# A change to a kernel

A Trainium2 kernel in Tile. Each change is traced through the code before it is run; then its result is given, and at the end why.

## The inputs

From the reference program:

~~~python
D_MODEL = 1024
BATCH = 1
SEQ = 1024
DEPTH = 1
DEC_BATCH = 1
DEC_SEQ = 64
PAST_LEN = 512
CHUNK = 64
N_META = 16
HEAD_DIM = 64
D_ATT = D_MODEL // 2
D_CONV = D_MODEL - D_ATT
N_HEADS = D_ATT // HEAD_DIM
N_KV = 2
GROUP = N_HEADS // N_KV
KV_DIM = N_KV * HEAD_DIM
WINDOW = 128
BAND_CHUNKS = -(-WINDOW // CHUNK) + 1
CONV_W = 31
RMS_EPS = 1e-6
LN_EPS = 1e-5
ATTN_SCALE = HEAD_DIM ** -0.5
SPLIT_IDX = [D_ATT, D_ATT + KV_DIM, D_ATT + 2 * KV_DIM, 2 * D_ATT + 2 * KV_DIM,
             2 * D_ATT + 2 * KV_DIM + 2 * D_CONV]
D_IN = 2 * D_ATT + 2 * KV_DIM + 3 * D_CONV
kernel_name = "hymba_swa_sink_conformer_conv_stream_step"
_drawn_inputs = setup_inputs
def setup_inputs(seed: int = 0) -> dict:
    key = jax.random.key(seed)
    ks = jax.random.split(key, 18)
    rows = min(WINDOW, PAST_LEN)
    f32 = jnp.float32
    nrm = lambda k, shp: jax.random.normal(k, shp, f32)
    return {
        "x_prompt": nrm(ks[0], (BATCH, SEQ, D_MODEL)),
        "x_sample": nrm(ks[1], (DEC_BATCH, DEC_SEQ, D_MODEL)),
        "cache_k": nrm(ks[2], (DEPTH, DEC_BATCH, rows, N_KV, HEAD_DIM)),
        "cache_v": nrm(ks[3], (DEPTH, DEC_BATCH, rows, N_KV, HEAD_DIM)),
        "state_conv": 0.5 * nrm(ks[4], (DEPTH, DEC_BATCH, CONV_W - 1, D_CONV)),
        "meta_tokens": nrm(ks[5], (N_META, D_MODEL)),
        "g_pre": 1.0 + 0.05 * nrm(ks[6], (DEPTH, D_MODEL)),
        "w_in": nrm(ks[7], (DEPTH, D_MODEL, D_IN)) * D_MODEL ** -0.5,
        "sinks": 0.5 * nrm(ks[8], (DEPTH, N_HEADS)),
        "g_att": 1.0 + 0.05 * nrm(ks[9], (DEPTH, D_ATT)),
        "conv_w": nrm(ks[10], (DEPTH, CONV_W, D_CONV)) * CONV_W ** -0.5,
        "ln_g": 1.0 + 0.05 * nrm(ks[11], (DEPTH, D_CONV)),
        "ln_b": 0.02 * nrm(ks[12], (DEPTH, D_CONV)),
        "w_pw": nrm(ks[13], (DEPTH, D_CONV, D_CONV)) * D_CONV ** -0.5,
        "g_conv": 1.0 + 0.05 * nrm(ks[14], (DEPTH, D_CONV)),
        "w_out": nrm(ks[15], (DEPTH, D_ATT + D_CONV, D_MODEL)) * (D_ATT + D_CONV) ** -0.5,
        "g_post": 1.0 + 0.05 * nrm(ks[16], (DEPTH, D_MODEL)),
    }
def setup_inputs(seed=0):
    import zlib
    import numpy as np
    out = dict(_drawn_inputs(seed))
    spreads = {}
    factors = {'sinks': 8.0, 'ln_b': 5.586}
    for name, (base, spread) in spreads.items():
        noise = np.random.default_rng([zlib.crc32(name.encode()), seed]).standard_normal(out[name].shape)
        drawn = base * np.exp(spread * noise) if base else spread * noise
        out[name] = __import__('jax').numpy.asarray(drawn.astype(out[name].dtype))
    for name, factor in factors.items():
        out[name] = (out[name] * factor).astype(out[name].dtype)
    return out
~~~

## The kernel

This version passes the check below.

~~~python
from contextlib import ExitStack, contextmanager
import numpy as np
import concourse.bass as bass
import concourse.tile as tile
from concourse import mybir
from concourse.masks import make_identity
from concourse._compat import with_exitstack
F32 = mybir.dt.float32
F32R = mybir.dt.float32r
AF = mybir.ActivationFunctionType
ALU = mybir.AluOpType
P = 128
D = 1024
SEQ = 1024
DEC = 64
META = 16
NTOK = SEQ + DEC + META
NQ = SEQ + DEC
KT = D // P
HD = 64
NH = 8
W = 31
LEFT = W - 1
UW = LEFT + SEQ + LEFT + DEC
HW = UW - LEFT
SOFF = SEQ + LEFT
CH = ((0, 384), (384, 768), (768, NTOK))
LNC = ((0, 280), (280, 560), (560, 840), (840, HW))
LNR = ((0, 256), (256, 512), (512, 768), (768, HW))
NCHUNK = SEQ // HD
NKEY = 192 + META + 1
RMS_EPS = 1e-6
LN_EPS = 1e-5
QT, AT, BT, GAT, GBT = 0, 4, 8, 12, 16
KM, VM = 20, 21
PW = 22
WORDER = [AT, BT, AT + 1, BT + 1, KM, AT + 2, BT + 2, VM, AT + 3, BT + 3] + [
    QT, QT + 1, QT + 2, QT + 3, GBT, GBT + 1, GBT + 2, GAT, GBT + 3, GAT + 1, GAT + 2, GAT + 3, PW, PW + 1]
@with_exitstack
def layer_kernel(ctx: ExitStack, tc: tile.TileContext, x, x_fm, w_in, w_pw, w_out, vec, g_post,
                 bias_in, cache_kT, cache_k, cache_v, stateT,
                 y_p, y_s, nk_p, nv_p, nc_p, nk_s, nv_s, nc_s):
    nc = tc.nc
    @contextmanager
    def prio(p):
        old = tc.cur_priority
        tc.cur_priority = p
        yield
        tc.cur_priority = old
    keep = tc.keep_in_program_order
    pinned = [True]
    class Engine:
        def __init__(self, engine):
            self.engine = engine
        def __getattr__(self, name):
            op = getattr(self.engine, name)
            def call(*a, **k):
                ins = op(*a, **k)
                return keep(ins) if pinned[0] else ins
            return call
    act, dve, pool = Engine(nc.scalar), Engine(nc.vector), Engine(nc.gpsimd)
    def mm(*a, **k):
        return tc.keep_in_program_order(nc.tensor.matmul(*a, **k))
    def tp(*a, **k):
        return tc.keep_in_program_order(nc.tensor.transpose(*a, **k))
    const = ctx.enter_context(tc.tile_pool(name="const", bufs=1))
    bigp = ctx.enter_context(tc.tile_pool(name="bigp", bufs=1))
    wp = ctx.enter_context(tc.tile_pool(name="wp", bufs=2))
    m4 = ctx.enter_context(tc.tile_pool(name="m4", bufs=2))
    sm = ctx.enter_context(tc.tile_pool(name="sm", bufs=2))
    psum = ctx.enter_context(tc.tile_pool(name="psum", bufs=1, space=bass.MemoryType.PSUM))
    def ps_tile(tag, bufs, name):
        return psum.tile([P, 512], F32, tag=tag, bufs=bufs, name=name)
    def chunks(ap):
        return ap.rearrange("p (c q) -> p c q", q=HD)
    def mm_ps(name):
        return ps_tile("mm", 3, name)
    def qtile(name, shape, dt=F32):
        return sm.tile(list(shape), dt, tag="qb", bufs=1, name=name)
    def slot(tag, name, shape=(P, 1152), dt=F32):
        return m4.tile(list(shape), dt, tag=tag, bufs=4 if tag == "B" else 2, name=name)
    URG = -100000
    ident = const.tile([P, P], F32, name="ident")
    make_identity(nc, ident)
    ones_m = const.tile([P, P], F32, name="ones_m")
    dve.memset(ones_m, 1.0 / 512.0)
    mhalf = const.tile([P, 1], F32, name="mhalf")
    dve.memset(mhalf, -0.5)
    zero = const.tile([P, 1], F32, name="zero")
    dve.memset(zero, 0.0)
    warm = const.tile([P, 1], F32, name="warm")
    act.activation(warm, mhalf, AF.Sigmoid)
    vt = const.tile([P, 28 + 4 * W], F32, name="vec_t")
    bias = const.tile([P, 4, NKEY], F32, name="bias")
    kwh = [[const.tile([P, NKEY + 1], F32R, name=f"kwh{i}_{g}") for g in range(2)] for i in range(2)]
    kwl = [const.tile([P, NKEY + 1], F32R, name=f"kwl{i}") for i in range(2)]
    vB = [const.tile([P, P], F32, name=f"vB{i}") for i in range(2)]
    kTb = sm.tile([P, NTOK], F32, tag="kT", bufs=1, name="kTb")
    vTb = sm.tile([P, NTOK], F32, tag="vT", bufs=1, name="vTb")
    H = const.tile([P, 4, HW], F32, name="H")
    sqc = const.tile([P, HW], F32, name="sqc")
    ra = const.tile([P, 9], F32, name="ra")
    rc = const.tile([P, 9], F32, name="rc")
    g_pre = vt[:, 0:8]
    g_ac = vt[:, 8:16]
    ln_g = vt[:, 16:20]
    ln_b = vt[:, 20:24]
    snk = vt[:, 24:28]
    def conv_w(i, j):
        return vt[:, 28 + i * W + j:29 + i * W + j]
    raws = {}
    halves = {}
    pre = {}
    def load_raw(p, parts=((0, KT),)):
        if p < len(WORDER) and (p not in raws or parts[0][0]):
            m = WORDER[p]
            src = w_in[m] if m < PW else w_pw[m - PW]
            if not parts[0][0]:
                raws[p] = wp.tile([P, KT, P], F32, tag="wraw", bufs=2, name=f"wraw{m}") if p != 2 else None
            for a, b in parts:
                if p == 2:
                    halves[a] = sm.tile([P, 4, P], F32, tag="asq", bufs=2, name=f"wraw{m}_{a}")
                    nc.sync.dma_start(halves[a], src[:, a * P:b * P].rearrange("p (k c) -> p k c", c=P))
                    continue
                nc.sync.dma_start(raws[p][:, a:b], src[:, a * P:b * P].rearrange("p (k c) -> p k c", c=P))
    def split_w(p, on_dve=False, dst=None, a=0, b=KT):
        m = WORDER[p]
        load_raw(p)
        if not a:
            pre[m] = dst or (wp.tile([P, KT, P], F32R, tag="whi", name=f"whi{m}"),
                             wp.tile([P, KT, P], F32R, tag="wlo", name=f"wlo{m}"))
        hi, lo = pre[m]
        raw, hi, lo = halves[a] if p == 2 else raws[p][:, a:b], hi[:, a:b], lo[:, a:b]
        if on_dve:
            dve.tensor_copy(hi, raw)
        else:
            act.activation(hi, raw, AF.Copy)
        pool.tensor_tensor(out=lo, in0=raw, in1=hi.bitcast(F32), op=ALU.subtract)
    def ahead(mi, n):
        p = WORDER.index(mi)
        if n == 0:
            load_raw(p + 2)
        if n == (0 if AT <= mi < BT else 2 if BT <= mi < GAT else 1):
            split_w(p + 1)
    KG = ((0, 3), (3, 6), (6, KT))
    xT = []
    xg = {}
    rbc = {}
    hoff = ((0, 0), (1344, 1344), (0, 384))
    rx = {}
    diag = {}
    Hflat = H.rearrange("p a b -> p (a b)")
    def width(n):
        return CH[n][1] - CH[n][0]
    def load_x(n, g):
        w = width(n)
        a, b = KG[g]
        if g == 0:
            xT.append(bigp.tile([P, KT, 2, w], F32R, tag=f"big{n}", name=f"xT{n}"))
        t = slot(("T", "P", "B")[g], f"x{n}_{g}") if n < 2 else (kTb, vTb, sqc)[g]
        xg[n, g] = t[:, :(b - a) * w].rearrange("p (k t) -> p k t", t=w)
        o = KT * CH[n][0]
        keep(nc.sync.dma_start(xg[n, g], x_fm[:, o + a * w:o + b * w].rearrange("p (k t) -> p k t", t=w)))
    def split_x(n, k):
        hi_x(n, k)
        lo_x(n, k)
    def hi_x(n, k):
        src = xg[n, k // 3][:, k % 3]
        hi = xT[n][:, k, 0, :]
        act.activation(hi, src, AF.Copy, scale=g_pre[:, k:k + 1])
    def lo_x(n, k):
        src = xg[n, k // 3][:, k % 3]
        hi, lo = xT[n][:, k, 0, :], xT[n][:, k, 1, :]
        dve.scalar_tensor_tensor(out=lo, in0=src, scalar=g_pre[:, k:k + 1], in1=hi.bitcast(F32),
                                 op0=ALU.mult, op1=ALU.subtract)
    def rstd_of(dst, ss, r, n):
        dve.tensor_scalar(out=ss[:r, 0:1], in0=ss[:r, 0:1], scalar1=1.0 / n, scalar2=RMS_EPS,
                                op0=ALU.mult, op1=ALU.add)
        pool.tensor_tensor(out=dst[:r], in0=ss[:r, 0:1], in1=mhalf[:r], op=ALU.pow)
    def sq_of(n, k):
        w = width(n)
        o = hoff[n][k // 4] + k * w
        return Hflat[:, o:o + w]
    def square_x(n, g):
        w = width(n)
        a, b = KG[g]
        for k0, k1 in ((a, b),) if n < 2 or g != 1 else ((a, a + 1), (a + 1, b)):
            o = hoff[n][k0 // 4]
            act.activation(Hflat[:, o + k0 * w:o + k1 * w],
                           xg[n, g][:, k0 - a:k1 - a].rearrange("p k t -> p (k t)"), AF.Square)
    def pair_x():
        pool.tensor_tensor(out=sq_of(0, 6), in0=sq_of(0, 6), in1=sq_of(0, 7), op=ALU.add)
    def sum_x(n):
        w = width(n)
        for h in (4, 2, 1):
            o = hoff[n][h // 4] + h * w
            pool.tensor_tensor(out=Hflat[:, :h * w], in0=Hflat[:, :h * w], in1=Hflat[:, o:o + h * w], op=ALU.add)
    def renorm(g):
        a, b = KG[g]
        xf = xg[0, g]
        for k in range(a, b):
            act.activation(xf[:, k - a], xf[:, k - a], AF.Copy, scale=g_pre[:, k:k + 1])
        pool.tensor_tensor(out=xf, in0=xf, in1=rbc[0].unsqueeze(1).broadcast_to([P, b - a, 384]), op=ALU.mult)
    def resplit(g):
        a, b = KG[g]
        xf = xg[0, g]
        hi, lo = xT[0][:, a:b, 0, :], xT[0][:, a:b, 1, :]
        act.activation(hi, xf, AF.Copy)
        pool.tensor_tensor(out=lo, in0=xf, in1=hi.bitcast(F32), op=ALU.subtract)
    def add_x(n, g):
        a, b = KG[g]
        if n == 0:
            b = min(b, 7)
        for k in range(max(a, 1), b):
            dve.tensor_tensor(out=sq_of(n, 0), in0=sq_of(n, 0), in1=sq_of(n, k), op=ALU.add)
    def x_tiles(n):
        w = width(n)
        return [(j, o, min(P, w - o)) for j, o in enumerate(range(0, w, P))]
    def stat_x(n):
        ps = ps_tile("pt", 2, f"xs{n}")
        r = rx[n] = sm.tile([P, 4], F32, tag="rln", bufs=2, name=f"rx{n}")
        dve.memset(r, 1.0)
        for j, o, w in x_tiles(n):
            mm(ps[:w, 2 * j:2 * j + 2], lhsT=sq_of(n, 0)[:, o:o + w], rhs=ones_m[:, 0:2], start=True, stop=True)
        for j, o, w in x_tiles(n):
            dve.tensor_scalar(out=r[:w, j:j + 1], in0=ps[:w, 2 * j:2 * j + 1], scalar1=512.0 / D,
                              scalar2=RMS_EPS, op0=ALU.mult, op1=ALU.add)
        pool.tensor_tensor(out=r[:, :3], in0=r[:, :3], in1=mhalf.broadcast_to([P, 3]), op=ALU.pow)
    def diag_x(n):
        r = rx[n]
        diag[n] = sm.tile([P, 384], F32, tag="gate", bufs=7, name=f"xd{n}")
        for j, o, w in x_tiles(n):
            dve.tensor_scalar(out=diag[n][:, o:o + w], in0=ident[:, :w], scalar1=r[:, j:j + 1],
                              scalar2=512.0, op0=ALU.mult, op1=ALU.mult)
    def bcast_x(n):
        w = width(n)
        ps = ps_tile("pt", 2, f"xr{n}")
        mm(ps[:, :w], lhsT=ones_m, rhs=diag[n][:, :w], start=True, stop=True)
        rbc[n] = ps[:, :w]
        if n == 0:
            rbc[n] = sm.tile([P, 384], F32, tag="gate", bufs=7, name="rbc")
            act.activation(rbc[n], ps[:, :w], AF.Copy)
    def scale_x(n, g):
        a, b = KG[g]
        dve.tensor_tensor(out=xg[n, g], in0=xg[n, g],
                          in1=rbc[n].unsqueeze(1).broadcast_to([P, b - a, width(n)]), op=ALU.mult)
    KS = [(k, s) for k in range(KT) for s in range(3)]
    SK = [(k, s) for k in range(KT) for s in range(2)] + [(k, 2) for k in range(KT)]
    HK = [(k, s) for k in range(KT) for s in (0, 2, 1)]
    def unit(mi, n, done, seq=None, ps=None):
        c0, c1 = CH[n]
        if mi not in (KM, VM) and not (AT <= mi < GAT):
            c1 = min(c1, NQ)
        wd = c1 - c0
        box = []
        first = seq is not None
        seq = seq or (KS if n else SK)
        def step(k, s):
            def go():
                if not box:
                    box.append(ps_tile(ps, 2, f"g{mi}_{n}") if ps else mm_ps(f"g{mi}_{n}"))
                    if not first:
                        ahead(mi, n)
                hi, lo = pre[mi]
                lw, part = ((hi, 0), (hi, 1), (lo, 0))[s]
                mm(box[0][:, :wd], lhsT=lw[:, k, :], rhs=xT[n][:, k, part, :wd],
                   start=((k, s) == seq[0]), stop=((k, s) == seq[-1]))
                if (k, s) == seq[-1]:
                    with prio(URG):
                        done(box[0], n, c0, c1)
            return go
        return [step(k, s) for k, s in seq]
    queue = []
    taps = []
    pace = [8.6, 0]
    def tick():
        if taps:
            pace[1] += 1
            if pace[1] >= pace[0]:
                pace[1] -= pace[0]
                f, j = taps.pop(0)
                f(j)
    def fill(k):
        for _ in range(min(k, len(queue))):
            queue.pop(0)()
            tick()
    def drain():
        fill(len(queue))
    def ucols(c0, c1):
        out = []
        for a, b, off in ((0, SEQ, LEFT), (SEQ, NQ, 2 * LEFT), (NQ, NTOK, LEFT - NTOK)):
            s, e = max(c0, a), min(c1, b)
            if s < e:
                out.append((s, e, s + off))
        return out
    us = {}
    late = []
    def ab_units(i, seqs=(None,) * 3, ps=None):
        out = []
        pas = {}
        def start():
            us[i] = u = slot("B", f"u{i}")
            dve.memset(u[:, 0:LEFT - META], 0.0)
            nc.sync.dma_start(u[:, LEFT + SEQ:LEFT + SEQ + LEFT], stateT[:, i, :])
        def done_a(ps, n, c0, c1):
            if n == 0:
                start()
            pas[n] = ps
        def done_b(pb, n, c0, c1):
            if n or i > 1:
                sg = new_sg(n)
                act.activation(sg[:, :c1 - c0], pb[:, :c1 - c0], AF.Sigmoid)
                glu(sg, n, c0, c1)
                return
            box = []
            def first():
                sg = new_sg(n)
                box.append(sg)
                dve.tensor_tensor(out=sg, in0=pb[:, :384], in1=rbc[0], op=ALU.mult)
                act.activation(sg, sg, AF.Sigmoid)
            def second():
                dve.tensor_tensor(out=box[0], in0=box[0], in1=rbc[0], op=ALU.mult)
                glu(box[0], n, c0, c1)
            late.extend((first, second))
        def new_sg(n):
            return sm.tile([P, 384], F32, tag="gate", bufs=7, name=f"sg{i}_{n}")
        def glu(sg, n, c0, c1):
            u = us[i]
            for s, e, o in ucols(c0, c1):
                dve.tensor_tensor(out=u[:, o:o + e - s], in0=pas[n][:, s - c0:e - c0],
                                        in1=sg[:, s - c0:e - c0], op=ALU.mult)
            if n == 2:
                conv(i)
        for n in range(3):
            out.append((unit(AT + i, n, done_a, seqs[n], None if n else ps),
                        unit(BT + i, n, done_b, seqs[n], None if n else ps)))
        return out
    def conv_outs(i):
        u = us[i]
        ps = ps_tile("pt", 2, f"uo{i}")
        tp(ps[:LEFT, 0:P], u[:, SEQ:SEQ + LEFT], ident)
        tp(ps[:LEFT, P:2 * P], u[:, UW - LEFT:UW], ident)
        so = sm.tile([P, 2 * P], F32, tag="gate", bufs=7, name=f"uso{i}")
        act.activation(so[:LEFT], ps[:LEFT, :2 * P], AF.Copy)
        nc.sync.dma_start(nc_p[:, i * P:(i + 1) * P], so[:LEFT, 0:P])
        nc.sync.dma_start(nc_s[:, i * P:(i + 1) * P], so[:LEFT, P:2 * P])
    def conv(i):
        u = us[i]
        h = H[:, i, :]
        def tap(j):
            if j == 0:
                keep(dve.tensor_scalar(out=h, in0=u[:, 0:HW], scalar1=conv_w(i, 0), scalar2=None,
                                             op0=ALU.mult))
            else:
                keep(dve.scalar_tensor_tensor(out=h, in0=u[:, j:j + HW], scalar=conv_w(i, j), in1=h,
                                                    op0=ALU.mult, op1=ALU.add))
        taps.extend([(tap, j) for j in range(W)])
    def gtile(name):
        return sm.tile([P, 384], F32, tag="gate", bufs=7, name=name)
    rln = {}
    def ln_pre(n):
        a, b = LNR[n]
        hc = H[:, :, a:b]
        t = sqc[:, a:b]
        dve.tensor_tensor(out=t, in0=hc[:, 0], in1=hc[:, 1], op=ALU.add)
        dve.tensor_tensor(out=t, in0=t, in1=hc[:, 2], op=ALU.add)
        dve.tensor_tensor(out=t, in0=t, in1=hc[:, 3], op=ALU.add)
    def ln_mean(n):
        a, b = LNR[n]
        w = b - a
        hc = H[:, :, a:b]
        mu = mm_ps(f"mu{n}")
        mm(mu[:, :w], lhsT=ones_m, rhs=sqc[:, a:b], start=True, stop=True)
        dve.tensor_tensor(out=hc, in0=hc, in1=mu[:, :w].unsqueeze(1).broadcast_to([P, 4, w]),
                                op=ALU.subtract)
        v = sqc[:, a:b]
        act.activation(v, hc[:, 0], AF.Square)
        for i in range(1, 4):
            q = gtile(f"vq{n}_{i}")[:, :w]
            act.activation(q, hc[:, i], AF.Square)
            pool.tensor_tensor(out=v, in0=v, in1=q, op=ALU.add)
    def ln_tiles(n):
        a, b = LNR[n]
        return [(j, o, min(P, b - a - o)) for j, o in enumerate(range(0, b - a, P))]
    def ln_var(n):
        a, b = LNR[n]
        ps = mm_ps(f"var{n}")
        r = rln[n] = sm.tile([P, 4], F32, tag="rln", bufs=2, name=f"rln{n}")
        dve.memset(r, 1.0)
        for j, o, w in ln_tiles(n):
            mm(ps[:w, 2 * j:2 * j + 2], lhsT=sqc[:, a + o:a + o + w], rhs=ones_m[:, 0:2], start=True, stop=True)
        for j, o, w in ln_tiles(n):
            dve.tensor_scalar(out=r[:w, j:j + 1], in0=ps[:w, 2 * j:2 * j + 1], scalar1=LN_EPS,
                                    scalar2=None, op0=ALU.add)
        nt = len(ln_tiles(n))
        pool.tensor_tensor(out=r[:, :nt], in0=r[:, :nt], in1=mhalf.broadcast_to([P, nt]), op=ALU.pow)
    def ln_diag(n):
        a, b = LNR[n]
        d = sqc[:, a:b]
        for j, o, wt in ln_tiles(n):
            dve.tensor_scalar(out=d[:, o:o + wt], in0=ident[:, :wt], scalar1=rln[n][:, j:j + 1],
                                    scalar2=512.0, op0=ALU.mult, op1=ALU.mult)
    def ln_scale(n):
        a, b = LNR[n]
        w = b - a
        hc = H[:, :, a:b]
        ps = mm_ps(f"rstd{n}")
        mm(ps[:, :w], lhsT=ones_m, rhs=sqc[:, a:b], start=True, stop=True)
        dve.tensor_tensor(out=hc, in0=hc, in1=ps[:, :w].unsqueeze(1).broadcast_to([P, 4, w]),
                                op=ALU.mult)
    def ln_silu(n):
        a, b = LNC[n]
        w = b - a
        hc = H[:, :, a:b]
        for i in range(4):
            keep(act.activation(H[:, i, a:b], H[:, i, a:b], AF.Silu, scale=ln_g[:, i:i + 1],
                                      bias=ln_b[:, i:i + 1]))
        zh = slot("T", f"zh{n}", (P, 4, 280), F32R)
        zl = slot("P", f"zl{n}", (P, 4, 280), F32R)
        keep(act.activation(zh[:, :, :w], hc, AF.Copy))
        dve.tensor_tensor(out=zl[:, :, :w], in0=hc, in1=zh[:, :, :w].bitcast(F32),
                                op=ALU.subtract)
        return zh, zl
    def pointwise(n, wpw):
        a, b = LNC[n]
        w = b - a
        zh, zl = zs[n]
        for m in range(4):
            hi, lo = wpw[m // 2]
            off = 4 * (m % 2)
            ps = mm_ps(f"pw{n}_{m}")
            for s, (lw, z) in enumerate(((hi, zh), (lo, zh), (hi, zl))):
                for k in range(4):
                    mm(ps[:, :w], lhsT=lw[:, off + k, :], rhs=z[:, k, :w],
                       start=(k == 0 and s == 0), stop=(k == 3 and s == 2))
            with prio(URG):
                dve.tensor_tensor(out=H[:, m, a:b], in0=ps[:, :w], in1=gbs[m][:, a:b], op=ALU.mult)
                if m == 0:
                    act.activation(sqc[:, a:b], ps[:, :w], AF.Square)
                else:
                    t = sm.tile([P, 384], F32, tag="gate", bufs=7, name=f"csq{n}_{m}")
                    act.activation(t[:, :w], ps[:, :w], AF.Square)
                    pool.tensor_tensor(out=sqc[:, a:b], in0=sqc[:, a:b], in1=t[:, :w], op=ALU.add)
    def row_rstd(src, r, dst, name):
        ps = mm_ps(name)
        for o in range(0, P, r):
            mm(ps[o:o + r, 0:2], lhsT=src, rhs=ones_m[:, 0:2], start=True, stop=True)
        r = P
        t = sm.tile([P, 1], F32, tag="rr", bufs=2, name=name + "t")
        dve.tensor_scalar(out=t[:r], in0=ps[:r, 0:1], scalar1=RMS_EPS, scalar2=None,
                                op0=ALU.add)
        pool.tensor_tensor(out=dst[:r], in0=t[:r], in1=mhalf[:r], op=ALU.pow)
    asq = {}
    kb = HD + META
    att = {}
    kqs = {}
    def split_keys(i, src, a, b):
        for g in range(2):
            gs = slice(g * HD, (g + 1) * HD)
            os = slice((1 - g) * HD, (2 - g) * HD)
            act.activation(kwh[i][g][gs, a:b], src[gs], AF.Copy)
            act.activation(kwh[i][g][os, a:b], src[gs], AF.Copy)
            pool.tensor_tensor(out=kwl[i][gs, a:b], in0=src[gs], in1=kwh[i][g][gs, a:b].bitcast(F32),
                                    op=ALU.subtract)
    def att_prep(c, i):
        if c == NCHUNK:
            split_keys(i, kc, 0, P)
            split_keys(i, kTb[:, SEQ:NQ], P, 192)
        else:
            lo = max(0, P - HD * c)
            split_keys(i, kTb[:, c * HD - P + lo:c * HD + HD], lo, 192)
        qs = sm.tile([P, 2, 4, HD], F32R, tag="qs", bufs=2, name=f"qs{c}")
        for g in range(2):
            gs = slice(g * HD, (g + 1) * HD)
            os = slice((1 - g) * HD, (2 - g) * HD)
            act.activation(qs[gs, g], qb[gs, c], AF.Copy)
            pool.tensor_tensor(out=qs[os, g], in0=qb[gs, c], in1=qs[gs, g].bitcast(F32), op=ALU.subtract)
        kqs[c] = (kwh[i], kwl[i], qs)
    def att_scores(c):
        sample = c == NCHUNK
        lo = 0 if sample else max(0, P - HD * c)
        ka = P - lo
        t0 = c * HD
        kh, kl, qs = kqs.pop(c)
        sps = [ps_tile("s", 2, f"s{c}_{g}") for g in range(2)]
        for j in range(2):
            out = [sps[g][:, j * 256 + lo:j * 256 + NKEY + 1] for g in range(2)]
            qj = qs[:, :, 2 * j:2 * j + 2, :].rearrange("p g t q -> p g (t q)")
            for g in range(2):
                mm(out[g], lhsT=qj[:, g], rhs=kh[g][:, lo:], start=True, stop=False)
            for g in range(2):
                gs = slice(g * HD, (g + 1) * HD)
                mm(out[g], lhsT=qj[gs, g], rhs=kl[gs, lo:], start=False, stop=True)
        T = slot("T", f"T{c}", (P, 4, NKEY))
        st = sm.tile([P, 12], F32, tag="st", bufs=2, name=f"st{c}")
        att[c] = (sample, lo, ka, t0, T)
        for j in range(2):
            for g in range(2):
                i = 2 * g + j
                keep(dve.tensor_tensor_reduce(
                    out=T[:, i, lo:], in0=sps[g][:, j * 256 + lo:j * 256 + NKEY],
                    in1=bias[:, i, lo:], scale=-0.125, scalar=3.0e38, op0=ALU.add, op1=ALU.min,
                    accum_out=st[:, i:i + 1]))
        def exps():
            for i in (0, 2, 1, 3):
                act.activation(T[:, i, lo:], T[:, i, lo:], AF.Exp, scale=-1.0,
                               bias=st[:, i:i + 1], accum_out=st[:, 4 + i:5 + i])
        def norm():
            keep(dve.reciprocal(st[:, 8:12], st[:, 4:8]))
            for i in range(4):
                keep(dve.tensor_scalar(out=T[:, i, lo:], in0=T[:, i, lo:],
                                             scalar1=st[:, 8 + i:9 + i], scalar2=None, op0=ALU.mult))
        return exps, norm
    def att_transpose(c):
        sample, lo, ka, t0, T = att[c]
        pt = slot("P", f"PT{c}", (P, 2, 512))
        if ka:
            pa = ps_tile("pt", 2, f"pa{c}")
            for i in range(4):
                tp(pa[:ka, i * P:(i + 1) * P], T[:, i, lo:P], ident)
            act.activation(pt[:ka, 0, :], pa[:ka, :], AF.Copy)
        pb = ps_tile("pt", 2, f"pb{c}")
        for i in range(4):
            tp(pb[:kb, i * P:(i + 1) * P], T[:, i, P:P + kb], ident)
        keep(dve.tensor_copy(pt[:kb, 1, :], pb[:kb, :]))
        vps = ps_tile("av", 1, f"vps{c}")
        vb = vB[c % 2]
        va = None
        if sample:
            va = vcache
        elif ka:
            tp(vps[:ka, P:2 * P], vTb[:, t0 - P + lo:t0], ident)
            va = sm.tile([P, P], F32, tag="va", bufs=2, name=f"va{c}")
        tp(vps[:HD, 0:P], vTb[:, t0:t0 + HD], ident)
        act.activation(vb[:HD], vps[:HD, 0:P], AF.Copy)
        if ka and not sample:
            act.activation(va[:ka], vps[:ka, P:2 * P], AF.Copy)
        att[c] += (pt, va, vb)
    def att_values(c):
        sample, lo, ka, t0, T, pt, va, vb = att[c]
        av = ps_tile("av", 1, f"av{c}")
        for part in range(2):
            for g in range(2):
                if part == 0 and ka:
                    mm(av[g * HD:(g + 1) * HD, :256], lhsT=va[:ka, g * HD:(g + 1) * HD],
                       rhs=pt[:ka, 0, g * 256:(g + 1) * 256], start=True, stop=False)
                if part == 1:
                    mm(av[g * HD:(g + 1) * HD, :256], lhsT=vb[:kb, g * HD:(g + 1) * HD],
                       rhs=pt[:kb, 1, g * 256:(g + 1) * 256], start=(ka == 0), stop=True)
        av4 = av[:, :256].rearrange("p (t q) -> p t q", t=4)
        act.activation(qb[:, c], av4, AF.Copy)
        Tt = c // 2
        if Tt not in asq:
            asq[Tt] = sm.tile([P, 4, P], F32, tag="asq", bufs=2, name=f"asq{Tt}")
        o = (c % 2) * HD
        act.activation(asq[Tt][:, :, o:o + HD], qb[:, c], AF.Square)
        if c % 2 or sample:
            w = HD if sample else P
            s = asq[Tt]
            pool.tensor_tensor(out=s[:, 0:2, :w], in0=s[:, 0:2, :w], in1=s[:, 2:4, :w], op=ALU.add)
            pool.tensor_tensor(out=s[:, 0, :w], in0=s[:, 0, :w], in1=s[:, 1, :w], op=ALU.add)
    def att_stats(Tt):
        w = HD if Tt == 8 else P
        row_rstd(asq[Tt][:, 0, :w], w, ra[:, Tt:Tt + 1], f"ra{Tt}")
    warm_ps = ps_tile("av", 1, "warm_ps")
    for _ in range(14):
        mm(warm_ps[:, :P], lhsT=ident, rhs=ident, start=True, stop=True)
    keep(nc.sync.dma_start(vt, vec))
    h1, h2 = (0, 4), (4, KT)
    load_x(0, 0)
    load_raw(0, [h1])
    load_raw(1, [h1])
    load_x(0, 1)
    load_raw(0, [h2])
    load_raw(1, [h2])
    load_x(0, 2)
    wq = qtile("wq", (P, 4, KT, P), F32R)
    split_x(0, 0)
    split_w(0, b=4)
    split_x(0, 1)
    split_w(1, True, b=4)
    split_x(0, 2)
    (a0, b0), (a1, b1) = ([list(u) for u in zip(*ab_units(i, (SK, KS, KS) if i else (SK, HK, HK), (None, "s")[i]))]
                          for i in range(2))
    def run(*units, at={}):
        for i, fs in enumerate(zip(*units)):
            for f in at.get(i, ()):
                f()
            for f in fs:
                f()
                tick()
    def call(f, *a, **k):
        return lambda: f(*a, **k)
    def by(u, m):
        return [lambda fs=u[i:i + m]: [f() for f in fs] for i in range(0, len(u), m)]
    S, N, L, H_, L_ = split_x, scale_x, call, hi_x, lo_x
    run(by(a0[0][:2 * KT], 2), by(b0[0][:2 * KT], 2), at={
        0: [L(square_x, 0, 0)],
        1: [L(add_x, 0, 0), L(S, 0, 3), L(S, 0, 4)],
        2: [L(split_w, 0, a=4), L(S, 0, 5), L(split_w, 1, True, a=4)],
        4: [L(S, 0, 6), L(S, 0, 7), L(square_x, 0, 1)],
        5: [L(square_x, 0, 2), L(load_raw, 2, [h1, h2]), L(load_x, 1, 0),
            L(load_x, 1, 1), L(load_x, 1, 2), L(load_raw, 3, [h1, h2]), L(add_x, 0, 1)],
        6: [L(pair_x)],
        7: [L(split_w, 2, dst=(wq[:, 0], wq[:, 1]), b=4), L(add_x, 0, 2)]})
    run(a0[0][2 * KT:])
    for g in range(3):
        load_x(2, g)
    run(b0[0][2 * KT:], at={
        3: [L(stat_x, 0)], 4: [L(split_w, 2, a=4), L(square_x, 1, 0), L(add_x, 1, 0)], 6: [L(square_x, 1, 1)]})
    run(a1[0], at={
        2: [L(square_x, 1, 2), L(diag_x, 0)],
        3: [L(add_x, 1, 1)],
        8: [L(bcast_x, 0), L(add_x, 1, 2), L(split_w, 3, dst=(wq[:, 2], wq[:, 3]), b=4)] + [L(square_x, 2, g) for g in range(3)],
        21: [L(stat_x, 1), late.pop(0), L(split_w, 3, a=4)],
        22: [L(diag_x, 1), late.pop(0)]})
    load_raw(4)
    load_raw(5)
    run(b1[0], at={
        0: [L(sum_x, 2)],
        8: [L(bcast_x, 1), L(N, 1, 0), L(H_, 1, 0), L(H_, 1, 1), L(N, 1, 1), L(L_, 1, 0), L(L_, 1, 1)],
        16: [L(S, 1, 2)]})
    run(by(a0[1], 3), by(b0[1], 3), at={
        0: [L(S, 1, 3), L(H_, 1, 4), L(H_, 1, 5), L(N, 1, 2), L(L_, 1, 4), L(L_, 1, 5)],
        1: [L(H_, 1, 6), L(H_, 1, 7)], 3: [L(stat_x, 2), L(L_, 1, 6), L(L_, 1, 7)], 4: [L(diag_x, 2)],
        5: [L(bcast_x, 2), L(N, 2, 0), L(S, 2, 0), L(S, 2, 1), L(N, 2, 1)]})
    run(by(a0[2], 3), by(b0[2], 3), at={
        0: [L(S, 2, 2), L(S, 2, 3)], 1: [L(S, 2, 4), L(S, 2, 5), L(renorm, 0)],
        2: [L(N, 2, 2), L(S, 2, 6), L(S, 2, 7)], 5: late, 7: [L(resplit, 0), L(renorm, 1)]})
    run(a1[1], at={4: [L(split_w, 4)], 12: [L(resplit, 1), L(renorm, 2)]})
    run(b1[1])
    run(a1[2], at={8: [L(resplit, 2)]})
    run(b1[2])
    qb = qtile("qb", (P, NCHUNK + 1, 4, HD))
    keep(nc.sync.dma_start(bias, bias_in))
    for t in range(4):
        dve.tensor_scalar(out=bias[:, t, NKEY - 1:NKEY], in0=snk[:, t:t + 1], scalar1=8.0,
                                scalar2=None, op0=ALU.mult)
    kc = sm.tile([P, P], F32, tag="asq", bufs=2, name="kc")
    keep(nc.sync.dma_start(kc, cache_kT))
    vcache = sm.tile([P, P], F32, tag="va", bufs=2, name="vcache")
    keep(nc.sync.dma_start(vcache, cache_v))
    keep(nc.sync.dma_start(nk_s[0:64], cache_k[64:128]))
    keep(nc.sync.dma_start(nv_s[0:64], cache_v[64:128]))
    def add_ab(i):
        pace[0] = 8.9
        for ua, ub in ab_units(i):
            queue.extend(ua + ub)
    def add_kv(mi, dst):
        pace[0] = 8.4
        for n in range(3):
            queue.extend(unit(mi, n, lambda ps, n, c0, c1: act.activation(
                dst[:, c0:c1], ps[:, :c1 - c0], AF.Copy)))
    def add_q(t):
        for n in range(3):
            queue.extend(unit(QT + t, n, lambda ps, n, c0, c1: act.activation(
                qb[:, c0 // HD:c1 // HD, t, :], chunks(ps[:, :c1 - c0]), AF.Copy)))
    gbs = {}
    def add_gb(t):
        def done(ps, n, c0, c1):
            if n == 0:
                gbs[t] = slot("B", f"gb{t}")
                pool.memset(gbs[t][:, SEQ:SOFF], 0.0)
            for s, e, o in ((c0, min(c1, SEQ), c0), (max(c0, SEQ), c1, SOFF)):
                if s < e:
                    act.activation(gbs[t][:, o:o + e - s], ps[:, s - c0:e - c0], AF.Copy)
        for n in range(3):
            queue.extend(unit(GBT + t, n, done))
    gas = []
    def gate_att(ready):
        for g in [g for g in gas if all(c in ready for c in range(g[2] // HD, g[3] // HD))]:
            gas.remove(g)
            t, n, c0, c1, gt = g
            keep(act.activation(gt[:, :c1 - c0], gt[:, :c1 - c0], AF.Silu))
            dst = qb[:, c0 // HD:c1 // HD, t, :]
            pool.tensor_tensor(out=dst, in0=dst, in1=chunks(gt[:, :c1 - c0]), op=ALU.mult)
    def add_ga(t):
        def done(ps, n, c0, c1):
            gt = sm.tile([P, 384], F32, tag="gate", bufs=7, name=f"ga{t}_{n}")
            act.activation(gt[:, :c1 - c0], ps[:, :c1 - c0], AF.Copy)
            gas.append((t, n, c0, c1, gt))
        for n in range(3):
            queue.extend(unit(GAT + t, n, done))
    add_kv(KM, kTb)
    fill(24)
    conv_outs(0)
    fill(36)
    conv_outs(1)
    drain()
    add_ab(2)
    drain()
    add_kv(VM, vTb)
    fill(60)
    conv_outs(2)
    drain()
    add_ab(3)
    fill(24)
    for i in range(2):
        split_keys(i, kTb[:, NQ:NTOK], 192, 208)
        for t in kwh[i] + [kwl[i]]:
            pool.tensor_copy(t[:, 208:], zero.broadcast_to([P, 2]))
    mps = ps_tile("pt", 2, "mps")
    tp(mps[:META, :P], vTb[:, NQ:NTOK], ident)
    for i in range(2):
        act.activation(vB[i][64:64 + META], mps[:META, :P], AF.Copy)
    ops_ = ps_tile("pt", 2, "ops")
    tp(ops_[:, 0:P], kTb[:, SEQ - P:SEQ], ident)
    tp(ops_[:, P:2 * P], vTb[:, SEQ - P:SEQ], ident)
    tp(ops_[:HD, 2 * P:3 * P], kTb[:, SEQ:NQ], ident)
    tp(ops_[:HD, 3 * P:4 * P], vTb[:, SEQ:NQ], ident)
    so = slot("P", "kvo", (P, 512))
    act.activation(so[:, 0:256], ops_[:, 0:256], AF.Copy)
    act.activation(so[:HD, 256:512], ops_[:HD, 256:512], AF.Copy)
    nc.sync.dma_start(nk_p, so[:, 0:P])
    nc.sync.dma_start(nv_p, so[:, P:2 * P])
    nc.sync.dma_start(nk_s[64:128], so[:HD, 2 * P:3 * P])
    nc.sync.dma_start(nv_s[64:128], so[:HD, 3 * P:4 * P])
    drain()
    pace[0] = 8.4
    for t in range(4):
        add_q(t)
    fill(60)
    conv_outs(3)
    drain()
    for add, t in ((add_gb, 0), (add_gb, 1), (add_gb, 2), (add_ga, 0), (add_gb, 3), (add_ga, 1),
                   (add_ga, 2), (add_ga, 3)):
        add(t)
    order = [NCHUNK] + list(range(NCHUNK))
    fill(72)
    pace[0] = 14
    fill(8)
    att_prep(order[0], 0)
    fill(16)
    L0, GATE, REST = 9, (13, 15), 60
    for i in range(max(len(order) + 1, L0 + 9)):
        left = len(order) + 1 - i
        quota = (max(24, -(-(len(queue) - REST) // left)) if i else 40) if left > 0 else 26
        n = i - L0
        if i == 2:
            pace[0] = 10
        if i < len(order):
            exps, norm = att_scores(order[i])
        if i + 1 < len(order):
            att_prep(order[i + 1], (i + 1) % 2)
        fill((32 if i == 1 else 4) if left > 0 else 0)
        if 0 < i <= len(order):
            att_transpose(order[i - 1])
        if i < len(order):
            exps()
        if i in GATE:
            gate_att(order[:i - 1])
        fill(8 if left > 0 else 4)
        if n == 0:
            while taps:
                f, j = taps.pop(0)
                f(j)
        for step, d in ((ln_pre, 0), (ln_diag, 2)):
            if n - d in (0, 2, 4, 6):
                step((n - d) // 2)
        if i < len(order):
            norm()
        fill(8 if left > 0 else 4)
        if 0 < i <= len(order):
            att_values(order[i - 1])
        if 3 <= i < len(order) + 3:
            c = order[i - 3]
            if c % 2 or c == NCHUNK:
                att_stats(c // 2)
        for step, d in ((ln_mean, 0), (ln_var, 1), (ln_scale, 2)):
            if n - d in (0, 2, 4, 6):
                fill(2)
                step((n - d) // 2)
        fill((quota - 20 if left > 0 else 8) - (2 if 0 <= n <= 8 else 0))
    pinned[0] = False
    zs = {n: ln_silu(n) for n in range(2)}
    for i in range(4):
        keep(act.activation(gbs[i][:, :HW], gbs[i][:, :HW], AF.Silu))
    pinned[0] = True
    split_w(len(WORDER) - 1, dst=[sm.tile([P, KT, P], F32R, tag=t, bufs=1, name=f"w1{t}")
                                  for t in ("kT", "vT")])
    pinned[0] = False
    gate_att(order)
    drain()
    gate_att(order)
    for n in range(4):
        if 0 < n < 3:
            zs[n + 1] = ln_silu(n + 1)
        pointwise(n, [pre[PW], pre[PW + 1]])
    att_stats(7)
    DVEHI = (0,1,2, 3)
    wo = {}
    order = [4, 5, 6, 7, 0, 1, 2, 3]
    for pz in range(3):
        ks = order[3 * pz:3 * pz + 3]
        bt = bigp.tile([P, len(ks), 2, D], F32R, tag=f"big{pz}", name=f"wo{pz}")
        for i, k in enumerate(ks):
            raw = wp.tile([P, KT * P], F32, tag="wraw", bufs=2, name=f"woraw{k}")
            nc.sync.dma_start(raw, w_out[k])
            hi = bt[:, i, 0, :]
            lo = bt[:, i, 1, :]
            if k in DVEHI:
                dve.tensor_scalar(out=hi, in0=raw, scalar1=g_ac[:, k:k + 1], scalar2=None, op0=ALU.mult)
            else:
                act.activation(hi, raw, AF.Copy, scale=g_ac[:, k:k + 1])
            dve.scalar_tensor_tensor(out=lo, in0=raw, scalar=g_ac[:, k:k + 1],
                                           in1=hi.bitcast(F32), op0=ALU.mult, op1=ALU.subtract)
            wo[k] = (hi, lo)
    gp = slot("B", "gpost", (P, D))
    nc.sync.dma_start(gp, g_post.broadcast_to([P, D]))
    def merged(T):
        r = P if T < 8 else HD
        h0 = T * P if T < 8 else SOFF
        mh = wp.tile([P, KT, P], F32R, tag="whi", name=f"mh{T}")
        ml = wp.tile([P, KT, P], F32R, tag="wlo", name=f"ml{T}") if T < 8 else mh[:, :, r:]
        for half in range(2):
            d = mh[:, 4 * half:4 * half + 4, :r]
            dl = ml[:, 4 * half:4 * half + 4, :r]
            if half:
                src = H[:, :, h0:h0 + r]
            else:
                src = qb[:, 2 * T:2 * T + r // HD].rearrange("p c t q -> p t c q")
                d = d.rearrange("p t (c q) -> p t c q", q=HD)
                dl = dl.rearrange("p t (c q) -> p t c q", q=HD)
            act.activation(d, src, AF.Copy)
            dve.tensor_tensor(out=dl, in0=src, in1=d.bitcast(F32), op=ALU.subtract)
        return mh, ml
    def parts(T, mh, ml, half):
        steps = ((P, ml, 0), (P, mh, 1), (P, mh, 0)) if T < 8 else ((HD, mh, 1), (P, mh, 0))
        out = [(k, m, lw, wo[k][i]) for k in range(4 * half, 4 * half + 4) for m, lw, i in steps]
        out.insert(0, out.pop(len(steps) - 1))
        return [u + (i == 0, i == len(out) - 1) for i, u in enumerate(out)]
    def rc_rstd(T):
        r = P if T < 8 else HD
        h0 = T * P if T < 8 else SOFF
        row_rstd(sqc[:, h0:h0 + r], r, rc[:, T:T + 1], f"rc{T}")
    for T in (0, 1, 8, 2, 3, 4, 5, 6, 7):
        t0 = T * P
        r = P if T < 8 else HD
        mh, ml = merged(T)
        xi = slot("T", f"xr{T}", (P, D))
        nc.sync.dma_start(xi[:r], x[t0:t0 + r])
        y = slot("B", f"y{T}", (P, D))
        junk = sm.tile([P, 512], F32, tag="asq", bufs=2, name=f"yj{T}")
        ss = sm.tile([P, 6], F32, tag="yss", bufs=3, name=f"yss{T}")
        cuts = [0, 512, 1024] if T < 7 or T == 8 else [0, 512, 768, 1024]
        for j, (j0, j1) in enumerate(zip(cuts, cuts[1:])):
            js = slice(j0, j1)
            for half in (1, 0):
                ps = mm_ps(f"y{T}_{j}_{half}")[:, :j1 - j0]
                for k, m, lw, rh, st, sp in parts(T, mh, ml, half):
                    mm(ps[:m], lhsT=lw[:, k, :m], rhs=rh[:, js], start=st, stop=sp)
                if T == 0 and j < 2 and half == 1:
                    rc_rstd(8 * j)
                if j == 1 and half == 0 and T < 7:
                    rc_rstd(T + 1)
                with prio(URG):
                    if half == 1:
                        act.activation(y[:, js], ps, AF.Copy, scale=rc[:, T:T + 1])
                    else:
                        dve.scalar_tensor_tensor(out=y[:, js], in0=ps, scalar=ra[:, T:T + 1],
                                                       in1=y[:, js], op0=ALU.mult, op1=ALU.add)
            if T == 8:
                act.activation(junk[:r], y[r:P, js], AF.Copy)
                dve.tensor_tensor(out=y[:r, js], in0=y[:r, js], in1=junk[:r], op=ALU.add)
            act.activation(junk[:r, :j1 - j0], y[:r, js], AF.Square, accum_out=ss[:r, j:j + 1])
            if j:
                dve.tensor_tensor(out=ss[:r, 0:1], in0=ss[:r, 0:1], in1=ss[:r, j:j + 1], op=ALU.add)
            if j1 == D:
                rstd_of(ss[:, 5:6], ss, r, D)
            dve.tensor_tensor(out=y[:r, js], in0=y[:r, js], in1=gp[:r, js], op=ALU.mult)
        o = slot("P", f"o{T}", (P, D))
        dst = y_p[t0:t0 + r] if T < 8 else y_s
        for j in range(1 if T < 7 else 2):
            js = slice(0, D) if T < 7 else slice(512 * j, 512 * j + 512)
            dve.scalar_tensor_tensor(out=o[:r, js], in0=y[:r, js], scalar=ss[:r, 5:6], in1=xi[:r, js],
                                           op0=ALU.mult, op1=ALU.add)
            nc.sync.dma_start(dst[:, js], o[:r, js])
_OUTS = [(1024, 1024), (64, 1024), (128, 128), (128, 128), (30, 512),
         (128, 128), (128, 128), (30, 512)]
_SHAPES = [(1, 1024, 1024), (1, 64, 1024), (1, 1, 128, 2, 64), (1, 1, 128, 2, 64),
           (1, 1, 30, 512), (1, 1, 128, 2, 64), (1, 1, 128, 2, 64), (1, 1, 30, 512)]
def _head_cols(base):
    return [np.r_[base + 64 * t:base + 64 * t + 64, base + 64 * (t + 4):base + 64 * (t + 4) + 64]
            for t in range(4)]
def _plain_cols(base, n):
    return [np.arange(base + 128 * i, base + 128 * (i + 1)) for i in range(n)]
def _layout(inputs):
    f = {k: np.asarray(v) for k, v in inputs.items()}
    x = np.concatenate([f["x_prompt"][0], f["x_sample"][0], f["meta_tokens"]], axis=0)
    w = f["w_in"][0].reshape(8, 128, -1)
    cols = (_head_cols(0) + _plain_cols(1280, 4) + _plain_cols(1792, 4) + _head_cols(768)
            + _plain_cols(2304, 4) + _plain_cols(512, 2))
    w_in = np.stack([w[:, :, c].transpose(1, 0, 2).reshape(128, 1024) for c in cols])
    hrow = np.concatenate(_head_cols(0))
    orow = np.concatenate([hrow, np.arange(512, 1024)])
    w_out = f["w_out"][0][orow].reshape(8, 128, 1024)
    pw = f["w_pw"][0].reshape(4, 128, 2, 2, 128)
    w_pw = pw.transpose(2, 1, 3, 0, 4).reshape(2, 128, 1024)
    fm = lambda a: a.reshape(-1, 128).T
    sinks = f["sinks"][0].reshape(4, 2)
    vec = np.concatenate([
        fm(f["g_pre"][0]), fm(f["g_att"][0][hrow]), fm(f["g_conv"][0]), fm(f["ln_g"][0]),
        fm(f["ln_b"][0]), np.repeat(sinks.T, 64, axis=0),
        f["conv_w"][0].reshape(31, 4, 128).transpose(2, 1, 0).reshape(128, 124)], axis=1)
    bias = np.zeros((2, 64, 4, NKEY), np.float32)
    dist = np.abs(np.arange(64)[:, None] + 128 - np.arange(192)[None, :]).astype(np.float32)
    for i in range(4):
        for h2 in range(2):
            bias[h2, :, i, :192] = -8.0 * 2.0 ** -(2 * i + h2 + 1) * dist
    st = f["state_conv"][0, 0].reshape(30, 4, 128).transpose(2, 1, 0)
    ck = f["cache_k"][0, 0].reshape(128, 128)
    cv = f["cache_v"][0, 0].reshape(128, 128)
    xk = x.T.reshape(KT, P, NTOK).transpose(1, 0, 2)
    x_fm = np.concatenate([xk[:, :, a:b].reshape(P, -1) for a, b in CH], axis=1)
    return [x, x_fm, w_in, w_pw, w_out, vec, f["g_post"].reshape(1, 1024),
            bias.reshape(128, 4, NKEY), ck.T, ck, cv, st]
_IN_NAMES = ["x", "x_fm", "w_in", "w_pw", "w_out", "vec", "g_post", "bias", "cache_kT", "cache_k",
             "cache_v", "stateT"]
def kernel(**inputs):
    import concourse.bacc as _bacc
    from concourse.bass_utils import run_bass_kernel_spmd as _run
    nc = _bacc.Bacc("TRN2", target_bir_lowering=False, num_devices=1)
    arrays, args = {}, []
    for name, a in zip(_IN_NAMES, _layout(inputs)):
        a = np.ascontiguousarray(a)
        arrays[f"in_{name}_dram"] = a
        args.append(nc.dram_tensor(f"in_{name}_dram", a.shape, mybir.dt.from_np(a.dtype),
                                   kind="ExternalInput").ap())
    for i, shape in enumerate(_OUTS):
        args.append(nc.dram_tensor(f"out_{i}_dram", shape, F32, kind="ExternalOutput").ap())
    with tile.TileContext(nc) as tc:
        layer_kernel(tc, *args)
    r = _run(nc, [arrays], core_ids=[0])
    return tuple(np.asarray(r.results[0][f"out_{i}_dram"]).reshape(s) for i, s in enumerate(_SHAPES))
~~~

## The check

Each version is built for the chip and then run in the instruction-level simulator with its race detector on. The run must end, and the outputs must be finite and agree with the reference within bounds. A version can fail by a data race, a semaphore race, a deadlock, NaN or inf, wrong values, a read of memory that it has not written, or a refusal by the build. The simulator fills memory that was never written with NaN and refuses most reads of bytes that still belong to an earlier tile. Tile gives a tile its slot at its first write; tiles of one tag take their slots in the order in which the code first writes them, while other ready work may be reordered; a deadlock over slots is found when the kernel is built. The race detector takes semaphore waits and drains, with what follows from them, as order. Queue order serves between TensorE's matmuls and transposes, except in the row-tile case below; on another engine it does not order a compute instruction's write after an earlier compute instruction's read, whatever the distance. It also counts as data races, when nothing orders them, two engines on one PSUM bank and 32-partition quadrant, reads included; two matmuls from different row tiles of one tiling mode into one bank and quadrant; and two Pool instructions in which different Q7 cores both read or both write the same 16 partitions, the cores being counted from each operand's start partition. A wait on an engine's compute instruction covers its earlier compute instructions. Most reads of SBUF or PSUM bytes last written under another tensor's name are refused, padding included.

## Change 1, to the kernel above

~~~diff
--- before.py
+++ after.py
@@ -726,7 +726,7 @@
                    (add_ga, 2), (add_ga, 3)):
         add(t)
     order = [NCHUNK] + list(range(NCHUNK))
-    fill(72)
+    fill(108)
     pace[0] = 14
     fill(8)
     att_prep(order[0], 0)
~~~

### Trace

1. The diff has one hunk: `fill(72)` becomes `fill(108)`, just before `pace[0] = 14`. It pops 36 more matmul steps from `queue` before the attention loop. Touched indirectly are the `done` callbacks (tags "mm", "B" and "gate"), the weight prefetches, the conv taps, and the loop's `quota`. No shape changes.

2. Queue layout. Each `unit` has 24 steps and each weight tile 72. The order is gb0 0-72, gb1 72-144, gb2 144-216, ga0 216-288, gb3 288-360, ga1 360-432, ga2 432-504, ga3 504-576. A `done` fires at each multiple of 24.

3. Does an earlier gb1 collide with u1 in tag "B" (4 slots)? The order of first writes is x0_2, x1_2, u0, u1, u2, u3, gb0 and so on, so gb1 follows the release of u1. Taps come from `pace`: 97 ticks at 8.6 give 11, KM 8 more (19), ab2 16 (35), VM 9 (44), ab3 16 (60), and q 35 (95). The taps of u0, u1 and u2 (93) are all issued before gb0. This closes for gb0, gb1 and gb2.

4. gb3 needs u3, whose tap is number 124. After 108 steps the count is 107 with residue 8.0. At pace 14, loop entry (step 132) has 109, i=0 ends with 112 and i=1 with 115. At pace 10, i=2 gives 118, i=3 120, i=4 123 at step 296, and the last tap comes near step 302. gb3's `pool.memset` is at step 312, after that tap. The "B" slots are safe, and the change moves this in the favourable direction.

5. Tag "gate" has 7 slots. `add_ga` takes one per `done` at steps 240, 264, 288, 384, 408, 432, 456, 480 and so on. Each is held until `gate_att`, which runs only at `GATE = (13, 15)` and after the loop. Does the earlier queue position overrun the 7?

6. First the old positions, as a check on the method. Entry is at 96, i=0 ends at 136, i=1 at 188 (quota 24 plus 28), then 24 per trip: 212, 236, 260, 284, 308, 332, 356, 380, 404. i=11 ends at 430, because two `fill(2)` calls make it 26, and i=12 at 454. The gate at i=13 is at step 458. Tiles from 240 to 456 are exactly 7, and the gate then frees the n=0 ones. At i=11, `ln_mean(1)` runs near step 426 with 5 gate tiles held, so its `vq` tiles fit.

7. New positions. Entry is at 108+8+16 = 132 and i=0 ends at 172. At i=1 the quota is max(24, ceil(344/17)=21) = 24, so the trip is 52 and ends at 224. Then come 248, 272, 296, 320, 344, 368, 392 (i=8), 416 (i=9) and 440 (i=10). The quota stays at 24 because the floor always wins, so the loop does not absorb the extra 36 steps.

8. Trip i=11 (n=2): fills of 4, 8 and 8 reach 460, then `fill(2)` reaches 462, then `ln_mean(1)`. Gate tiles written by then are ga0 (240, 264, 288), ga1 (384, 408, 432) and ga2_0 (456), which is 7. No `gate_att` has run, so all are still awaiting their Silu and multiply. `q = gtile("vq1_1")`, first written by `act.activation(q, ..., AF.Square)`, is an eighth live tile.

9. Can something free a slot meanwhile? The only later users of the seven are `keep(act.activation(gt..., AF.Silu))` and the Pool multiply in `gate_att`. They are emitted at i=13 or later. `pinned[0]` is True, so the wrapper passes vq1_1's Square through `keep`, and the Silu is kept too. Both are ScalarE instructions in program order, so the Silu cannot be placed ahead of the Square. The Square waits for a slot whose release lies behind it on its own engine. The URG priority on the ga copies cannot help, since they are kept as well.

10. Had vq1_1 passed, ga2_1 at step 480 (within i=12, steps 466-490) would meet the same shortage, since the i=13 gate comes only at step 494.

11. Remaining places. The prefetch in `ahead` keeps its order within each unit, and chunks 0 to 5 for the first gate are unchanged. An "mm" tile is released after its `done` copy. None of these adds an earlier failure.

12. Weighing: the certain fault is the cyclic wait on tag "gate" at vq1_1, which holds on every schedule because both ends are pinned on ScalarE. Slots are assigned when the kernel is built, so the build should report a deadlock before any simulated value or race matters.

Verdict before the run: it deadlocks (chance of passing: 4 in 100).

### Result

The version deadlocked.

~~~text
DeadlockException: Deadlock detected!
Tile gpost_4009 (needed by I-4010, InstDMACopy from kernel.py::809) is waiting for a slot of tag 'B' of pool 'm4' (bufs=4); all of that tag's slots are held by gb0_1712, gb1_1808, gb2_1953, gb3_2442.
Tile vq1_1_3072 (needed by I-3073, InstActivation from kernel.py::58) is waiting for a slot of tag 'gate' of pool 'sm' (bufs=7); all of that tag's slots are held by ga0_0_2154, ga0_1_2249, ga0_2_2348, ga1_0_2730, ga1_1_2827, ga1_2_2936, ga2_0_3041.
Tile woraw4_3975 (needed by I-3976, InstDMACopy from kernel.py::798) is waiting for a slot of tag 'wraw' of pool 'wp' (bufs=2); all of that tag's slots are held by wraw22_2939, wraw23_3269.
If the tiles on a line above must be live at the same time, raise bufs= for their tag or give some of them another tag.
  line 931, in kernel: with tile.TileContext(nc) as tc:
~~~

## Trying a fix

Steps 8 and 9 found this fault. The "gate" line's seven holders, ga0_0 to ga2_0, are their seven tiles, and vq1_1_3072 is the eighth. The lines for gpost_4009 and woraw4_3975 concern writes emitted after the loop. A release before ln_mean(1) is needed.

~~~diff
--- before.py
+++ after.py
@@ -732,5 +732,5 @@
     att_prep(order[0], 0)
     fill(16)
-    L0, GATE, REST = 9, (13, 15), 60
+    L0, GATE, REST = 9, (11, 13, 15), 60
     for i in range(max(len(order) + 1, L0 + 9)):
         left = len(order) + 1 - i
~~~

Chunks 0 to 5 are ready at i=11, so gating at step 444 frees ga0_0 and ga1_0; five tiles are held at ln_mean(1). The gate at 13 frees ga2_0; six are held at ln_mean(2), leaving one slot that its vq tiles share in turn. ga3_0 makes seven at 528, and the gate at 15 leaves three. The tight spot is i=13, but every release it needs is emitted earlier. A fault hidden behind the deadlock is the remaining risk. Chance of passing: 89 in 100.

The patched version passed the check.

The run confirms that a gate at i=11 ends the deadlock with `fill(108)` kept; nothing was run on a chip. The patch cures the fault by moving two releases forward and adding no slot. It splits the group of three n=0 Silus at i=13: those of `ga0_0` and `ga1_0` now run at i=11, and that of `ga2_0` stays at i=13. The gates at i=11, 13 and 15 all lie between the Exps of attention trips. The counts of five, six and three are recounted, not reported by the run. `ln_mean(2)` at i=13 keeps one spare slot, so a later lengthening of `fill` needs a new count there.

## Why change 1 failed

A tag's slot comes free only after the last use of its tile, and a wait whose release lies behind it on the same ordered engine can never end. The slot rule comes from the message and the setting; the order comes from `keep`.

With `fill(72)`, `ln_mean(1)` at step 426 found five gate tiles held, and the seventh was written at 456, just before the first `gate_att` at 458.

On a chip. The build stops while the instructions are being ordered, so no program exists and nothing reaches a chip.

The trace in hindsight. The verdict was right. Steps 8 and 9 decided it and hold. Recounted: entry 132, then 172, 224, 392 after i=8, 440 after i=10, 466 after i=11; tap 124 at step 303, before the memset of `gb3` at 312. The shortage of step 10, `ga2_1` at 480 before a gate at 494, was not reached in the failing run. The patched version lacks it: the gate at step 444 leaves four tiles, and `ga2_1` is the sixth.

To carry over. When a change moves a producer queue ahead of a loop that releases its tiles only at fixed trips, count the live tiles of the shared tag at every allocation before the first release and again between releases, short-lived scratch tiles included.
